# A change to a kernel

A Trainium2 kernel in raw Bass. Each change is traced through the code before it is run; then its result is given, and at the end why.

## The inputs

From the reference program:

~~~python
D_MODEL = 1024
BATCH = 1
SEQ = 512
DEPTH = 1
MEM_LEN = 256
HEAD_DIM = 64
ATTN_WIDTH = D_MODEL // 2
N_Q_HEADS = ATTN_WIDTH // HEAD_DIM
N_KV_HEADS = N_Q_HEADS // 4
Q_PER_KV = N_Q_HEADS // N_KV_HEADS
WINDOW = 128
BLOCK = 128
CONV_CH = D_MODEL // 4
CONV_WIDTH = 31
MEM_WIDTH = D_MODEL // 4
N_MEM_HEADS = MEM_WIDTH // HEAD_DIM
MIX_WIDTH = ATTN_WIDTH + CONV_CH + MEM_WIDTH
ROPE_THETA = 500000.0
ROPE_DIM = HEAD_DIM // 4
D_FF = 256 * math.ceil(8 * D_MODEL / 3 / 256)
EPS = 1e-6
Q_COLS = N_Q_HEADS * HEAD_DIM
KV_COLS = N_KV_HEADS * HEAD_DIM
GLU_COLS = 2 * CONV_CH
MQ_COLS = N_MEM_HEADS * HEAD_DIM
IN_COLS = Q_COLS + 2 * KV_COLS + GLU_COLS + MQ_COLS
SPLITS = [Q_COLS, Q_COLS + KV_COLS, Q_COLS + 2 * KV_COLS, Q_COLS + 2 * KV_COLS + GLU_COLS]
DEPTH_2 = 2
N_MIXERS = 2
N_HEADS = 16
N_KV_HEADS_2 = 4
GROUP = N_HEADS // N_KV_HEADS_2
IDX_HEADS = 8
IDX_DIM = 64
TOPK_MAX = 256
Q_BLOCK = 128
ROPE_THETA_2 = 10000.0
CONV_WIDTH_2 = 3
NORM_EPS = 1e-6
def setup_inputs(seed=0):
    out = dict(first_inputs(seed))
    for name, value in second_inputs(seed + 1).items():
        if name != "x":
            out[name + "_2"] = value
    return out
def setup_inputs(seed=0):
    import zlib
    import numpy as np
    out = dict(_drawn_inputs(seed))
    spreads = {}
    factors = {'g_q': 7.972,
     'g_k': 7.877,
     'sinks': 64.0,
     'b_dw': 3.859,
     'g_conv_ln': 2.918,
     'b_conv_ln': 8.0,
     'g_mem': 8.0,
     'g_mq': 8.0,
     'g_mk': 8.0,
     'norm1_g_2': 4.602,
     'norm2_g_2': 7.299,
     'attn_q_norm_g_2': 8.0,
     'attn_k_norm_g_2': 8.0,
     'idx_k_ln_g_2': 8.0,
     'idx_k_ln_b_2': 8.0}
    for name, (base, spread) in spreads.items():
        noise = np.random.default_rng([zlib.crc32(name.encode()), seed]).standard_normal(out[name].shape)
        drawn = base * np.exp(spread * noise) if base else spread * noise
        out[name] = __import__('jax').numpy.asarray(drawn.astype(out[name].dtype))
    for name, factor in factors.items():
        out[name] = (out[name] * factor).astype(out[name].dtype)
    return out
~~~

## The kernel

This version passes the check below. Parts that the changes do not touch are left out, as marked.

~~~python
from contextlib import ExitStack
import math
import numpy as np
import concourse.bass as bass
from concourse import mybir
ALU = mybir.AluOpType
ACT = mybir.ActivationFunctionType
F32 = mybir.dt.float32
F32R = mybir.dt.float32r
BF16 = mybir.dt.bfloat16
I32 = mybir.dt.int32
AX_X = mybir.AxisListType.X
P = 128
T = 512
# ... lines 15 to 19 left out
TT = T // P
# ... lines 21 to 24 left out
LEAD = 3
# ... lines 26 to 29 left out
ADA = 512
# ... lines 31 to 60 left out
class Marks:
    def __init__(self, sem, keys):
        self.sem, self.keys, self.given = sem, list(keys), 0
        self.value = {k: n + 1 for n, k in enumerate(self.keys)}
        assert len(self.value) == len(self.keys)
    def at(self, key):
        assert self.keys[self.given] == key, (key, self.keys[self.given])
        self.given += 1
        return self.sem
def build(nc, A, out):
    ctx = ExitStack()
    with ctx:
        def sem(name):
            return ctx.enter_context(nc.semaphore(name))
# ... lines 75 to 91 left out
        (matsA, _, qnA, ropA, memx, mh_hi, mh_lo, qA, kA, vA, mq, mk, mv, _, glu, conv, sig, pA, pTA, hsA, hrA,
         ident16A, mask16A, qscA, qnsA, osbA) = stage_memory([
            ("matsA", NMATS, F32), ("roomA", 2 * P, F32), ("qnA", 2 * T, F32), ("ropA", 2 * T, F32), ("memx", KC * M, F32), ("mh_hi", KC * M, F32R), ("mh_lo", KC * M, F32R),
            ("qA", 4 * T, F32), ("kA", T, F32), ("vA", TT * 2 * HV, F32), ("mq", 2 * T, F32), ("mk", 2 * M, F32),
# ... lines 96 to 99 left out
        _, outA_lo, outA_hi = stage_memory([("under_outA", 4 * P, F32), ("outA_lo", KC * T, F32R), ("outA_hi", KC * T, F32R)])
        (matsB, _, qB, kB, vB, qi, ki, _, dmask, score, relu, pB, pTB, qnB, hsB, hrB, ropB, kraw,
         ident16B, mask16B, qscB, qnsB, osbB) = \
            stage_memory([
                ("matsB", NMATS, F32), ("roomB", 2 * P, F32), ("qB", 8 * T, F32), ("kB", 2 * T, F32), ("vB", TT * 4 * HV, F32),
                ("qi", 4 * T, F32), ("ki", T, F32), ("roomB2", 2 * T, F32), ("dmask", 9 * P, BF16),
                ("score", 9 * P, F32), ("relu", 2 * T, F32), ("pB", 4 * T, F32),
                ("pTB", 4 * T, F32), ("qnB", 2 * T, F32), ("hsB", 2 * T, F32), ("hrB", T, F32), ("ropB", 2 * T, F32),
                ("kraw", T, F32), ("ident16B", P, BF16), ("mask16B", 2 * P, BF16), ("qscB", 64, F32), ("qnsB", 64, F32),
                ("osbB", 4 * P, F32)])
        _, ada_turned = stage_memory([("under_turned", 42 * T, F32), ("ada_turned", ADA, F32)])
        _, raw2_hi, raw2_lo = stage_memory([("under_raw2", 28 * T, F32), ("raw2_hi", KC * T, F32R), ("raw2_lo", KC * T, F32R)])
        zc, _, c_sb, tap, y_hi, y_lo = stage_memory([
# ... lines 113 to 123 left out
        token_std = keep("token_std", TT)
        token_rstd = keep("token_rstd", TT)
# ... lines 126 to 131 left out
        wi = keep("wi", TT * 8)
        spare = keep("spare", 1)
        ada_four = keep("ada_four", ADA // P)
        ada_room = nc.dram_tensor("ada_room", (P, 4 * TT), F32).ap()
        ada_part, ada_back = wi[:, 0:4 * TT], wi[:, 4 * TT:8 * TT]
        tab_one, tab_two, tab_sin, tab_cos = (ada_raw[:, n * T:(n + 1) * T] for n in range(4))
        def bank(n):
            return ps[:, n * T:(n + 1) * T]
# ... lines 140 to 144 left out
        def f32(ap):
            return ap.bitcast(F32)
# ... lines 147 to 149 left out
        PAIRS_A = [("win", j, b) for j in range(4) for b in range(TT)] + [("mem", j, b) for j in range(2) for b in range(TT)]
        PAIRS_B = [("dsa", j, b) for b in range(TT) for j in range(8)]
        TILES_A = ["g0", "a0", "kA", "g1", "a1", "vA", "qA0", "qA1", "qA2", "qA3", "mq0", "mq1",
                   "mk0", "mk1", "mv0", "mv1"]
        TILES_B = ["ki", "wi", "qi0", "qi1", "qi2", "qi3", "vB0", "vB1", "kB0", "kB1"] + [f"qB{t}" for t in range(8)]
        first_job, at = {}, 0
        for stage, count in (("ffn0", UP_JOBS + DOWN_JOBS), ("mixA", len(TILES_A)), ("outA", KC),
                             ("ffn1", UP_JOBS + DOWN_JOBS), ("mixB", len(TILES_B)), ("outB", KC),
# ... lines 158 to 234 left out
        HEADS = [t for t in TILES_A + TILES_B if has_norm(t) or has_rope(t)]
# ... lines 236 to 238 left out
        def step_of_rope(t):
            if t == "ki":
                return 6
            at = (TILES_A if t in TILES_A else TILES_B).index(t)
# ... lines 243 to 246 left out
        ROPES = [t for tiles in (TILES_A, TILES_B) for m in range(len(tiles) + 4) for t in ropes_at(tiles, m)]
# ... lines 248 to 259 left out
        h_roped = Marks(sem("h_roped"), ROPES)
        def ring_of(t):
            mine = [u for u in RINGED if (u in TILES_A) == (t in TILES_A)]
            return mine, mine.index(t)
# ... lines 264 to 270 left out
        def turned(t):
            if t == "qB7":
# ... lines 273 to 281 left out
        def norm_columns(t, which):
            n = [u for u in NORMS if (u in TILES_A) == (t in TILES_A)].index(t)
            hr, count = (hrA if t in TILES_A else hrB), (2 * MT if t[:2] == "mk" else 2 * TT)
            return hr[:, which * 64 + n * 8:which * 64 + n * 8 + count]
        evac = Marks(sem("evac"), [t for t in TILES_A + TILES_B if is_token_major(t) or t == "ki" or t[0] == "g"])
        TURNED = [t for t in TILES_A + TILES_B if is_token_major(t)]
        v_turned = Marks(sem("v_turned"), TURNED)
        v_done = Marks(sem("v_done"), TURNED)
        def tile_bank(t):
            if t in TILES_B:
                return bank(TILES_B.index(t) % 4)
            m = TILES_A.index(t)
# ... lines 294 to 303 left out
        QUERIES = [t for t in TILES_A if is_query(t)], [t for t in TILES_B if is_query(t)]
        PAIRS = PAIRS_A + PAIRS_B
        HALVES = [pair + (half,) for pair in PAIRS for half in range(2)]
        GROUPS = [("a", n) for n in range(len(PAIRS_A) // 2)] + [("b", n) for n in range(len(PAIRS_B) // 2)]
# ... lines 308 to 311 left out
        def group_of(pair):
            return GROUPS[PAIRS.index(pair) // 2]
        def first_pair(group):
            return PAIRS[2 * GROUPS.index(group)]
        def group_places(low, group):
            kind, j, b = first_pair(group)
            turned = bank(7)[:, 0:2 * P]
            if kind == "dsa":
                return ((h_lo if low else h_hi)[:, j * T:(j + 2) * T].rearrange("p (k t) -> p k t", k=2)
                        [:, :, b * P:(b + 1) * P], turned.rearrange("p (k t) -> p k t", k=2))
            return (oA_lo if low else oA_hi)[j if kind == "win" else 6 + j][:, b * P:(b + 2) * P], turned
        def scores_of(pair, n):
            s = 2 * (PAIRS.index(pair) % 2)
            return ps[:, s * T:(s + 2) * T].rearrange("p (h k) -> p h k", h=2)[:, :, 0:n]
        def small2(what, pair):
            at = 4 * what + 2 * (PAIRS.index(pair) % 2)
            return small[:, at:at + 2]
        def small4(what, group):
            at = 16 + 16 * what + 4 * (GROUPS.index(group) % 4)
            return small[:, at:at + 4]
        u_score = Marks(sem("u_score"), PAIRS)
        u_masked = Marks(sem("u_masked"), [p for p in PAIRS if masked_by_dve(p)])
        u_max = Marks(sem("u_max"), PAIRS)
        u_scaled = Marks(sem("u_scaled"), [p for p in PAIRS if p[0] == "win"])
        u_negmax = Marks(sem("u_negmax"), PAIRS)
        u_exp = Marks(sem("u_exp"), HALVES)
        u_turned = Marks(sem("u_turned"), PAIRS)
        u_pt_act = Marks(sem("u_pt_act"), PAIRS)
        SINKS = [g for g in GROUPS if first_pair(g)[0] == "win"]
        s_shift = Marks(sem("s_shift"), [p for p in PAIRS if p[0] == "win"])
        s_exp = Marks(sem("s_exp"), SINKS)
        s_sum = Marks(sem("s_sum"), SINKS)
        o_out = Marks(sem("o_out"), GROUPS)
# ... lines 345 to 353 stand in the diff
        i_sum = Marks(sem("i_sum"), IDX)
        TOPS = []
        for b in range(1, TT):
            TOPS += [(b, "tri")] + [(b, r, s) for r in range(ROUNDS) for s in ("max", "take")] + [(b, "mask")]
        top = Marks(sem("top"), TOPS)
        ROUND_LIST = [(b, r) for b in range(1, TT) for r in range(ROUNDS)]
        TOPS_AT = {8: (0, 1), 9: (4, 1), 10: (5, 2), 11: (4, 1), 12: (0, 2), 13: (3, 0), 14: (3, 0), 15: (3, 0), 16: (3, 0),
                   17: (1, 0)}
        TOP_EARLY = sum(before + between for before, between in TOPS_AT.values())
        TAPS_AT = {2: 3, 3: 3, 4: 6, 5: 6, 6: 5, 7: 6, 8: 3, 9: 5, 10: 5, 11: 5, 12: 4}
        LATE_TAPS = 2 * CONV_A - sum(TAPS_AT.values())
        LEAVES_BANK = [CONV_A - 1, CONV_A - LATE_TAPS - 1]
        def index_slot(m, part):
            at = 4 * (m - 6) + 2 * part - 2
            return IDX[max(at, 0):at + 2] if 0 <= at < len(IDX) else []
        def index_step(m):
            return index_slot(m, 0) + index_slot(m, 1)
        starts = {1: 0, 2: 2 * P, 3: 5 * P}
        TAB = ["ang", "turns", "whole", "r1p", "r1", "r2p", "r2", "r3p", "r3", "clamp"]
        d_conv = Marks(sem("d_conv"), [(t, c) for c in range(2) for t in range(CONV_A)])
        d_misc = Marks(sem("d_misc"),
# ... lines 375 to 386 left out
        def query_column(pair):
            kind, j, b = pair
            return (j + 4 if kind == "mem" else j) * 2 * TT + b * 2
        def turned_and_kept(pair, pT, width):
            n, at = keys_of(pair), 2 * (PAIRS.index(pair) % 2) * width
# ... lines 392 to 396 left out
        def after(eng, marks, key):
            eng.wait_ge(marks.sem, marks.value[key])
# ... lines 399 to 403 left out
        def _(sp):
# ... lines 405 to 439 left out
            def swap_halves(t):
                if t in TILES_A:
                    sp.wait_ge(swaps_cleared, 1)
                if t in RINGED:
# ... lines 444 to 446 left out
                    if t == "qB7":
# ... lines 448 to 453 left out
                for head in range(0, P, HD):
                    for to, of in ((head, head + half), (head + half, head)):
                        sp.dma_start(turned(t)[to:to + half, :], straight(t)[of:of + half, :]).then_inc(rot_sem(t)[0], 16)
            def mixer(tiles, mix, last, weights):
                J = first_job[mix]
                for j in range(len(tiles) + KC):
                    if j < len(tiles):
                        width = KC * 8 if tiles[j] == "wi" else WT
                        if tiles is TILES_B and j in (4, 5):
# ... lines 463 to 466 left out
                    due = [t for t in tiles if has_rope(t) and j == tiles.index(t) + {"q": 7, "k": 10 if t == "ki" else 9}[t[0]]]
# ... lines 468 to 472 left out
            mixer(TILES_B, "mixB", "outB", "w_mix_b")
# ... lines 474 to 482 left out
        def _(pool):
# ... lines 484 to 506 left out
            def split(first):
# ... lines 508 to 510 left out
                for half in range(2):
                    at = slot * WT + half * WT // 2
                    low = pool.tensor_tensor(w_lo[:, at:at + WT // 2], w_raw[:, at:at + WT // 2],
                                             f32(w_hi[:, at:at + WT // 2]), ALU.subtract)
                low.then_inc(w_lo_done, 1)
            def tables(which, positions, freq, turn):
                pool.wait_ge(ada_sum_done, 8 * ADA_PER_FFN * turn + 4)
                if turn == 2:
                    after(pool, h_roped, "qA3")
# ... lines 520 to 531 left out
                pool.tensor_scalar(tab_two, tab_two, ROUNDER, None, ALU.subtract).then_inc(did("whole"), 1)
                for part, step, before in ((PI_A, "r1", "whole"), (PI_B, "r2", "r1"), (PI_C, "r3", "r2")):
                    stands(before)
                    pool.tensor_scalar(tab_sin, tab_two, part, None, ALU.mult).then_inc(did(step + "p"), 1)
                    stands(step + "p")
                    pool.tensor_tensor(tab_one, tab_one, tab_sin, ALU.subtract).then_inc(did(step), 1)
# ... lines 538 to 541 left out
            for j in range(LEAD):
                split(first_job["mixA"] + j)
            pool.wait_ge(x_done, 16)
            pool.memset(pTA[:, :], 0.0)
            pool.memset(pA[:, T:2 * T], 0.0).then_inc(swaps_cleared, 1)
            pool.dma_start(memx[:, :], A["mem"]).then_inc(stage_in, 16)
            pool.dma_start(matsA[:, :], A["mats"]).then_inc(stage_in, 16)
            def halve_memory(part, done, before):
                after(pool, g_misc, before)
                pool.tensor_tensor(qA[:, 0:part * M], qA[:, 0:part * M], qA[:, part * M:2 * part * M], ALU.add)\
                    .then_inc(g_misc.at(done), 1)
            for j in range(LEAD, len(TILES_A) + KC):
                split(first_job["mixA"] + j)
                if j == 5:
                    pool.wait_ge(stage_in, 32)
                    pool.tensor_tensor(qA[:, :], memx[:, :], memx[:, :], ALU.mult).then_inc(g_misc.at("mem_sq"), 1)
                    halve_memory(4, "mem_sum4", "mem_sq")
                if j == 6:
                    halve_memory(2, "mem_sum2", "mem_sum4")
                    halve_memory(1, "mem_sum", "mem_sum2")
                if j == 11:
                    after(pool, a_misc, "mem_hi")
# ... lines 564 to 569 stand in the diff
            for j in range(LEAD):
                split(first_job["mixB"] + j)
# ... lines 572 to 577 stand in the diff
                    after(pool, i_sum, (1, 5))
                if j == 11:
                    after(pool, i_sum, (2, 1))
                if 15 <= j <= 20:
                    after(pool, h_roped, f"qB{j - 15}")
                split(first_job["mixB"] + j)
            after(pool, h_roped, "qB7")
            ada_steps(2)
        @block.tensor
        def _(pe):
            def product(ready, dest, pairs, first, last):
                for n, ((s_hi, s_lo), (m_hi, m_lo)) in enumerate(pairs):
                    if ready:
                        ready(n)
                    pe.matmul(dest, s_hi, m_hi, start=first and n == 0, stop=False)
                    pe.matmul(dest, s_hi, m_lo, start=False, stop=False)
                    mm = pe.matmul(dest, s_lo, m_hi, start=False, stop=last and n == len(pairs) - 1)
                return mm
            def weights(first, k, width=P):
                at = (first % RING) * WT + k * width
                return w_hi[:, at:at + width], w_lo[:, at:at + width]
            def take(first, i=0, step=4):
                pe.wait_ge(w_lo_done, i * step + (first + 1 + RING))
            def moving(k, lo=0, width=T):
                return h_hi[:, k * T + lo:k * T + lo + width], h_lo[:, k * T + lo:k * T + lo + width]
            def norm_total(n):
                pe.wait_ge(ss_done, (KC + 1) * (n + 1))
                for b in range(TT):
                    mm = pe.matmul(bank(6)[:, b:b + 1], ssum[:, b * P:(b + 1) * P], ones[:, 0:1], start=True, stop=True)
                mm.then_inc(total_done, 1)
            def idle(count):
                for _ in range(count):
                    pe.matmul(bank(7)[:, 0:P], ones[:, :], ones[:, :], start=True, stop=True)
            def norm_spread(n):
# ... lines 612 to 614 left out
                for b in range(TT):
# ... lines 616 to 618 left out
            def first_two(js, n, pairs=1):
# ... lines 620 to 627 left out
                for pair in range(pairs):
                    last = pair == pairs - 1
# ... lines 630 to 644 left out
            def ffn(n):
                J = first_job[f"ffn{n}"]
                N = 2 * n
                def up(i, first=False, normed_first=None):
# ... lines 649 to 659 left out
                    for s in range(2 * RAW_PAIRS.get(N, 1) if first else 2 if normed_first == 0 else 0, 4):
# ... lines 661 to 663 left out
                        ready = (lambda k: pe.wait_ge(h_lo_done, N * KC + k + 1)) if s == normed_first else None
                        product(ready, bank(s), [(weights(J + s, k), moving(k)) for k in range(KC)], True, True)\
# ... lines 666 to 674 left out
                        c0, c1 = DOWN_CUTS[part], DOWN_CUTS[part + 1]
                        product(None, bank(4 + tile),
                                [(weights(js, c - c0), (chunk(hid_hi, c), chunk(hid_lo, c))) for c in range(c0, c1)],
                                part == 0, part == 3).then_inc(job_done, 1)
                up(0, True, 2)
                if n == 0:
                    up(1, False, 0)
                with pe.Fori(2 if n == 0 else 1, FC // 2) as i:
                    up(i)
                with pe.Fori(0, KC // 2) as i:
                    down(i)
            def project(stage, r, ready_sem, ready, hi, lo):
                J = first_job[stage]
                with pe.Fori(0, KC // 4) as i:
                    for s in range(4):
                        pe.wait_ge(x_done, i * 4 + (8 * r + s - 3))
                        take(J + s, i)
                        chunk_ready = (lambda k: pe.wait_ge(ready_sem, ready - KC + k + 1)) if s == 0 else None
                        product(chunk_ready, bank(s), [(weights(J + s, k), (hi[k], lo[k])) for k in range(KC)],
                                True, True)\
                            .then_inc(job_done, 1)
# ... lines 696 to 701 stand in the diff
                        mm.then_inc(job_done, 1)
            def out_rest(stage, r, hi, lo):
                J = first_job[stage]
                for s in range(2, KC):
                    pe.wait_ge(x_done, 8 * r + s - 3)
                    take(J + s)
                    product(None, bank(s % 4), [(weights(J + s, k), (hi[k], lo[k])) for k in range(KC)], True, True)\
                        .then_inc(job_done, 1)
            def freed(tiles, m):
                if m < 4:
                    return
                t = tiles[m - 4] if tiles is TILES_B else tiles[{4: 1, 5: 0}.get(m, m - 2)]
                if is_token_major(t):
                    after(pe, v_done if tiles is TILES_B else evac, t)
                elif t == "ki" or t[0] == "g":
                    after(pe, evac, t)
                elif t[0] == "a":
                    after(pe, glu_done, t)
                elif is_query(t) or t[:2] == "qi":
                    after(pe, h_scaled, t)
                else:
                    after(pe, h_gained, t)
            def tile_job(tiles, stage, m, n_norm, between):
# ... lines 725 to 727 left out
                ready = (lambda k: pe.wait_ge(h_lo_done, n_norm * KC + k + 1)) if m == 2 else None
# ... lines 729 to 732 left out
                for k in range(KC):
                    if ready:
                        ready(k)
# ... lines 736 to 746 left out
            def turn_tile(tiles, m):
# ... lines 748 to 752 left out
                rows, blocks = (8 if t == "wi" else P), (MT if t[:2] == "mv" else TT)
# ... lines 754 to 757 left out
            def head_sum(t, mats):
# ... lines 759 to 761 left out
                if is_query(t):
# ... lines 763 to 766 left out
                    q = QUERIES[t[1] == "B"].index(t)
                    for b in range(TT):
                        at = q * 2 * TT + b * 2
# ... lines 770 to 777 left out
                for b in range(MT if t[:2] == "mk" else TT):
# ... lines 779 to 782 left out
            def head_spread(t):
# ... lines 784 to 788 left out
                elif h_normed.value[t] > 1:
                    after(pe, h_normed, h_normed.keys[h_normed.value[t] - 2])
                rstd = norm_columns(t, 1)
                for b in range(MT if t[:2] == "mk" else TT):
# ... lines 793 to 797 left out
            def attention(pairs, score, turn, values, sums, std, beside_exp):
                for u in range(len(pairs) + 5):
                    if u == 2:
                        after(pe, a_misc, std)
                        after(pe, u_score, pairs[1])
                        idle(beside_exp)
                    if u < len(pairs):
                        score(pairs[u])
                    if 2 <= u < len(pairs) + 2:
                        turn(pairs[u - 2])
                    if 3 <= u < len(pairs) + 3:
                        values(pairs[u - 3])
                    if u >= 5 and u % 2 == 1:
                        group_turn(group_of(pairs[u - 4]))
                    sums(u)
            def pair_score(pair, q_of, k_of, ident, mask):
                X, n = PAIRS.index(pair), keys_of(pair)
                if X >= 2 and PAIRS[X - 2][0] in ("dsa", "win", "mem"):
                    after(pe, u_exp, PAIRS[X - 2] + (1,))
                to = scores_of(pair, n)
                for half in range(2):
                    rows = slice(half * HD, (half + 1) * HD)
                    mm = pe.matmul(to[:, half, :], q_of(rows), k_of(rows), start=True, stop=mask is None)
                if mask is not None:
                    for half in range(2):
                        mm = pe.matmul(to[:, half, :], ident, mask, start=False, stop=True)
# ... lines 824 to 830 left out
            def pair_turn(pair, p, width, mats):
                X, n = PAIRS.index(pair), keys_of(pair)
                if X >= 1:
                    kept_before(PAIRS[X - 1])
                for half, to in enumerate(turned_places(pair)):
                    after(pe, u_exp, pair + (half,))
                    at = (2 * (X % 2) + half) * width
                    for c in range(n // P):
                        mm = pe.transpose(to[:, c * P:(c + 1) * P], p[:, at + c * P:at + (c + 1) * P], mats[:, 0:P])
                mm.then_inc(u_turned.at(pair), 1)
            def kept_before(pair):
                after(pe, u_pt_act, pair)
            def pair_values(pair, pT, width, values_of):
                X, n = PAIRS.index(pair), keys_of(pair)
                group = group_of(pair)
                G = GROUPS.index(group)
                kept_before(pair)
                if X % 2 == 0 and G >= 1:
                    after(pe, o_norm, GROUPS[G - 1])
                for half in range(2):
                    at = (2 * (X % 2) + half) * width
                    slot = 2 * (X % 2) + half
                    vs = values_of(half)
                    for c, v in enumerate(vs):
                        mm = pe.matmul(bank(6)[:, slot * HV:(slot + 1) * HV], pT[:, at + c * P:at + (c + 1) * P], v,
                                       start=c == 0, stop=c == len(vs) - 1)
                if X % 2 == 1:
                    mm.then_inc(o_out.at(group), 1)
            def group_turn(group):
# ... lines 860 to 866 stand in the diff
                    mm = pe.transpose(bank(7)[:, c * P:(c + 1) * P], osb[:, at:at + P], mats[:, 0:P])
                mm.then_inc(o_turned.at(group), 1)
            pe.wait_ge(job_done, RING)
            idle(30)
            pe.wait_ge(prep, 1)
            ffn(0)
            first_two(first_job["mixA"], 1)
            pe.wait_ge(stage_in, 32)
            def betweenA(m, part):
                if part == 0 and m >= 2 and TILES_A[m - 2] in h_normed.value:
                    head_spread(TILES_A[m - 2])
                if part == 0 and is_token_major(TILES_A[m - 1]):
                    turn_tile(TILES_A, m - 1)
                if part == 0 and has_norm(TILES_A[m - 1]):
                    head_sum(TILES_A[m - 1], matsA)
                if part == 0 and m == 6:
                    after(pe, g_misc, "mem_sum")
                    for q in range(MT):
                        mm = pe.matmul(bank(7)[:, 64 + q:65 + q], qA[:, q * P:(q + 1) * P], ones[:, 0:1],
                                       start=True, stop=True)
                    mm.then_inc(p_misc.at("mem_total"), 1)
# ... lines 888 to 897 left out
            def sumsA(u):
# ... lines 899 to 903 left out
                if LATE_TAPS + 9 <= u < LATE_TAPS + 9 + TT:
# ... lines 905 to 908 left out
                    if b == TT - 1:
                        mm.then_inc(p_misc.at("conv_var"), 1)
                if u == len(PAIRS_A) + 2:
                    out_chunk("outA", 0, oA_hi, oA_lo, ("a", 1), True)
                    after(pe, d_misc, "conv_rstd")
                    for b in range(TT):
# ... lines 915 to 920 left out
            def scoreA(pair):
                kind, j, b = pair
                if PAIRS_A.index(pair) == 1:
                    after(pe, d_conv, (LEAVES_BANK[1], 1))
                if b == 0 and kind == "win":
                    after(pe, h_roped, f"qA{j}")
# ... lines 927 to 955 left out
            def index_pair(pair):
                I = IDX.index(pair[0])
                if I == 0:
                    after(pe, h_roped, "ki")
                if pair[0][0] == 1:
                    after(pe, h_roped, f"qi{pair[0][1] // 2}")
# ... lines 962 to 967 left out
            def betweenB(m, part):
                if part == 0 and m == 5:
                    head_spread("ki")
                if part == 0 and TILES_B[m - 2] in h_normed.value and m > 4:
                    head_spread(TILES_B[m - 2])
# ... lines 973 to 976 left out
                if part == 1 and m == 3:
                    turn_tile(TILES_B, 1)
                if part == 0 and is_token_major(TILES_B[m - 1]) and m > 2:
                    turn_tile(TILES_B, m - 1)
                if part == 0 and has_norm(TILES_B[m - 1]):
                    head_sum(TILES_B[m - 1], matsB)
# ... lines 983 to 986 left out
            for m in range(2, len(TILES_B)):
                tile_job(TILES_B, "mixB", m, 3, betweenB)
            betweenB(len(TILES_B), 0)
            def scoreB(pair):
                _, j, b = pair
                n = (b + 1) * P
                if b == 0:
                    after(pe, h_roped, f"qB{j}")
# ... lines 995 to 1000 left out
            def valuesB(pair):
                _, j, b = pair
                pair_values(pair, pTB, T, lambda half: [vB[:, ((j // 4) * 2 * TT + 2 * q + half) * HV:
                                                           ((j // 4) * 2 * TT + 2 * q + half + 1) * HV]
# ... lines 1005 to 1010 left out
            after(pe, h_scaled, "qB7")
# ... lines 1012 to 1020 left out
            for i in range(2):
                for q in range(0 if i else 2, 12):
                    ready = (lambda k: pe.wait_ge(h_lo_done, 5 * KC + k + 1)) if (i, q) == (0, 2) else None
                    pe.wait_ge(role_done[(q - 4) % 3], i * 4 + ((q - 4) // 3 + 3))
                    take(J + q, i, 12)
                    product(ready, bank(q % 4), [(weights(J + q, k), moving(k)) for k in range(KC)], True, True)\
# ... lines 1027 to 1030 left out
        def _(act):
            def split(first, i, step):
# ... lines 1033 to 1035 left out
                act.activation(chunk(w_hi, slot, WT), chunk(w_raw, slot, WT), ACT.Copy).then_inc(w_hi_done, 1)
            def lead(first, i=0, step=4):
                if first + LEAD < JOBS or step > 4:
                    split(first + LEAD, i, step)
# ... lines 1040 to 1044 left out
            def raw_high(j, gain, n=0):
                act.activation(raw_halves(n)[0][:, bass.ds(j * T, T)], x[:, bass.ds(j * T, T)], ACT.Copy, scale=gain[:, bass.ds(j, 1)])\
                    .then_inc(raw_hi_done, 1)
            def norm(n, shift):
                if n == 0:
                    split(RAW[n] + LEAD, 0, 4)
# ... lines 1051 to 1053 left out
                act.activation(token_std[:, :], bank(6)[:, 0:TT], ACT.Sqrt, bias=tiny[:, 0:1], scale=1.0 / D)\
                    .then_inc(std_done, 1)
                if n:
                    split(RAW[n] + LEAD, 0, 4)
# ... lines 1058 to 1078 left out
            def ffn(n, shift, next_gain=None):
                norm(2 * n, shift)
                J = first_job[f"ffn{n}"]
                def up(i, first=False):
                    for s in range(4):
# ... lines 1084 to 1086 left out
                        elif not (first and s == 0):
# ... lines 1088 to 1092 left out
                        elif first and s % 2 == 0 and u < RAW_PAIRS.get(2 * n, 0):
# ... lines 1094 to 1099 left out
                        elif s % 2 == 0:
# ... lines 1101 to 1103 left out
                        else:
                            act.wait_ge(hid_done, i * 2 + (F + 3))
                            act.activation(hid_hi[:, bass.ds(i * (2 * T) + u * T, T)], chunk(tmp, 2 + u), ACT.Copy)\
                                .then_inc(hid_hi_done, 1)
                def down(i, last):
                    for s in range(8):
                        if not (last and s >= 8 - LEAD):
                            split(J + UP_JOBS + s + LEAD, i, 8)
# ... lines 1112 to 1143 left out
            def head_scale(t, gain, dest):
                if t in RINGED and before_in_ring(t):
                    after(act, h_sin, before_in_ring(t))
                act.activation(dest, tile_bank(t), ACT.Copy, scale=gain).then_inc(h_scaled.at(t), 1)
            def head_gain(t, gain, dest):
# ... lines 1149 to 1151 left out
                act.activation(dest, tile_bank(t)[:, 0:W], ACT.Copy, scale=gain).then_inc(h_gained.at(t), 1)
            def keep_tile(t, m, dest, scale=1.0):
                after(act, v_turned, t)
                of = turn_bank(t)[:, 0:{"mv": M, "wi": TT * 8}.get(t[:2], T)]
                if t != "wi":
                    of = of.rearrange("p (h d) -> p h d", d=HD)
                act.activation(dest, of, ACT.Copy, scale=scale).then_inc(v_done.at(t), 1)
# ... lines 1159 to 1168 left out
                act.activation(std, bank(4)[:, at:at + std.shape[-1]], ACT.Sqrt, bias=tiny[:, 0:1], scale=1.0 / HD)\
                    .then_inc(h_std.at(t), 1)
            def exp_pair(pair, p, width, qsc):
                X, n = PAIRS.index(pair), keys_of(pair)
                after(act, u_negmax, pair)
                after_nth(act, u_turned, X - 2)
                q = query_column(pair)
                for half in range(2):
                    at = (2 * (X % 2) + half) * width
                    act.activation(p[:, at:at + n], scores_of(pair, n)[:, half, :], ACT.Exp,
                                   bias=small2(1, pair)[:, half:half + 1], scale=qsc[:, q + half:q + half + 1])\
                        .then_inc(u_exp.at(pair + (half,)), 1)
            def keep_turned(pair, pT, width):
                X, n = PAIRS.index(pair), keys_of(pair)
                after(act, u_turned, pair)
                after_nth(act, o_out, X // 2 - 1)
                act.activation(*turned_and_kept(pair, pT, width), ACT.Copy).then_inc(u_pt_act.at(pair), 1)
            def sink_exp(group):
                after(act, s_shift, PAIRS[2 * GROUPS.index(group) + 1])
                act.activation(small4(0, group), small4(0, group), ACT.Exp).then_inc(s_exp.at(group), 1)
            def group_high(group):
# ... lines 1190 to 1195 stand in the diff
                        keep_turned(pairs[u - 2], pT, width)
                    if u < len(pairs):
                        exp_pair(pairs[u], p, width, qsc)
                        if u % 2 and pairs[u][0] == "win":
                            sink_exp(group_of(pairs[u]))
                    if u >= 5 and u % 2 == 1:
                        group_high(group_of(pairs[u - 4]))
                    others(u)
            act.wait_ge(consts_in, 16)
            act.activation(c_act[:, :], col("c", 0, KC), ACT.Silu).then_inc(prep, 1)
            act.activation(sink8[:, :], col("sinks", 0, 8), ACT.Copy).then_inc(a_misc.at("sink8"), 1)
            def first_high(w):
                act.wait_ge(w_in[w], 16)
                act.activation(chunk(w_hi, w, WT), chunk(w_raw, w, WT), ACT.Copy).then_inc(w_hi_done, 1)
            first_high(0)
            for j in range(KC):
                act.wait_ge(x_in[j], 16)
                raw_high(j, col("g_ffn1", 0, KC))
                if j in (0, 4):
                    first_high(1 + j // 4)
                square_x(0, j, j % 2)
# ... lines 1217 to 1226 left out
            for m in range(2, len(TILES_A) + 1):
# ... lines 1228 to 1233 left out
                elif t == "kA":
                    head_gain(t, col("g_k"), straight(t))
                elif t[:2] == "mk":
                    head_gain(t, col("g_mk"), chunk(mk, int(t[2]), M))
                elif t in ("vA", "mv0", "mv1"):
# ... lines 1239 to 1242 left out
                    act.activation(features_of(t), tile_bank(t)[:, 0:T if t == "vA" else M], ACT.Copy)\
                        .then_inc(evac.at(t), 1)
                elif t == "g1":
# ... lines 1246 to 1251 left out
                if t == "vA":
                    keep_tile(t, m - 1, values_place(vA, 0, 2 * TT))
# ... lines 1254 to 1259 left out
                if m == 9:
                    after(act, d_misc, ("mem", KC - 1))
                    act.activation(mh_hi[:, :], memx[:, :], ACT.Copy).then_inc(a_misc.at("mem_hi"), 1)
                if m == 13:
                    query_std("A", 8 * len(QUERIES[0]))
            def conv_part(u):
# ... lines 1266 to 1269 left out
                if u == 25:
                    after(act, p_misc, "conv_var")
                    act.activation(hrA[:, 32:32 + TT], bank(5)[:, 0:TT], ACT.Sqrt, bias=tiny[:, 0:1], scale=1.0 / (2 * P))\
# ... lines 1273 to 1278 left out
                if u == 27:
                    for c in range(2):
                        after(act, a_misc, f"conv_y{c}")
                        act.activation(oA_hi[4 + c], chunk(conv, c), ACT.Copy).then_inc(g_hi.at(f"c{c}"), 1)
# ... lines 1283 to 1292 left out
            for m in range(2, len(TILES_B) + 1):
                t = TILES_B[m - 1]
# ... lines 1295 to 1299 left out
                elif t[:2] == "kB":
                    head_gain(t, col("g_k2"), straight(t))
                elif t == "wi":
# ... lines 1303 to 1305 left out
                else:
                    act.activation(features_of(t), tile_bank(t), ACT.Copy).then_inc(evac.at(t), 1)
                if m < len(TILES_B):
# ... lines 1309 to 1314 left out
                if t[:2] == "vB":
                    keep_tile(t, m - 1, values_place(vB, int(t[2]) * 2 * TT, 2 * TT))
# ... lines 1317 to 1320 left out
                for b, h in index_step(m):
                    n = (b + 1) * P
                    I = IDX.index((b, h))
# ... lines 1324 to 1334 left out
            for i in range(2):
                for q in range(12):
# ... lines 1337 to 1342 left out
                    elif role == 0:
                        act.wait_ge(job_done, i * 12 + (J + q + 1 + RING))
                        act.wait_ge(z_done, i * 4 + (l + 1))
                        act.activation(chunk(c_sb, l % 2), bank(q % 4), ACT.Copy).then_inc(c_done, 1)
                    if role == 2:
                        act.wait_ge(y_done, i * 4 + (l + 3))
                        act.activation(y_hi[:, bass.ds(i * (4 * T) + l * T, T)], chunk(tap, l % 2), ACT.Copy).then_inc(y_hi_done, 1)
# ... lines 1350 to 1352 left out
        def _(dve):
            def split(first, i=0, step=4):
                slot = first % RING
                dve.wait_ge(w_hi_done, i * step + (first + 1))
                dve.tensor_tensor(chunk(w_lo, slot, WT), chunk(w_raw, slot, WT), f32(chunk(w_hi, slot, WT)),
                                  ALU.subtract).then_inc(w_lo_done, 1)
            def lead(first, i=0, step=4):
                if first + LEAD < JOBS or step > 4:
                    split(first + LEAD, i, step)
# ... lines 1362 to 1374 left out
            def raw_low(r, j, gain):
                hi, lo = raw_halves(r)
                dve.wait_ge(raw_hi_done, j + (KC * r + 1))
                dve.scalar_tensor_tensor(lo[:, bass.ds(j * T, T)], x[:, bass.ds(j * T, T)], gain[:, bass.ds(j, 1)],
                                         f32(hi[:, bass.ds(j * T, T)]), ALU.mult, ALU.subtract).then_inc(raw_lo_done, 1)
# ... lines 1380 to 1391 left out
            def norm(n, gain, shift):
                if n == 0:
                    split(RAW[n] + LEAD)
                dve.wait_ge(std_done, n + 1)
                dve.reciprocal(token_rstd[:, :], token_std[:, :]).then_inc(rstd_done, 1)
                if n not in (0, 1, 3):
                    split(RAW[n] + LEAD)
# ... lines 1399 to 1410 left out
                for k in range(KC + 1):
# ... lines 1412 to 1420 left out
                    if k:
                        dve.wait_ge(h_hi_done, KC * n + k)
                        dve.scalar_tensor_tensor(chunk(h_lo, k - 1), chunk(tmp, (k - 1) % ring), shift[:, k - 1:k],
                                                 f32(chunk(h_hi, k - 1)), ALU.add, ALU.subtract)\
# ... lines 1425 to 1439 left out
            def ffn(n, gain, shift, gates, next_gain=None):
# ... lines 1441 to 1453 left out
                def hidden_low(i, u):
                    dve.wait_ge(hid_hi_done, i * 2 + (n * FC + u + 1))
                    at = bass.ds(i * (2 * T) + u * T, T)
                    dve.tensor_tensor(hid_lo[:, at], chunk(tmp, 2 + u), f32(hid_hi[:, at]), ALU.subtract)\
# ... lines 1458 to 1471 left out
                def up(i, modulation, first=False, totals=False):
                    for s in range(4):
# ... lines 1474 to 1476 left out
                        elif not (first and s == 0):
# ... lines 1478 to 1488 left out
                        elif raw and s % 2 == 0:
# ... lines 1490 to 1492 left out
                        elif raw:
# ... lines 1494 to 1506 left out
                        elif s % 2:
# ... lines 1508 to 1515 left out
                def down(i, last):
                    for s in range(8):
                        if last and n in (1, 2) and 8 - LEAD <= s < 10 - LEAD:
                            shift_through(2 * n + 1, s - (8 - LEAD))
                        if not (last and (n != 2 and s >= 8 - LEAD or s == 7)):
                            split(J + UP_JOBS + s + LEAD, i, 8)
# ... lines 1522 to 1528 left out
                        if last and n == 2 and s == 7:
                            split(J + UP_JOBS + s + LEAD, i, 8)
# ... lines 1531 to 1551 left out
            def project(stage, r, gates, next_gain):
                J = first_job[stage]
                clear_sum(r)
                for i in range(KC // 4):
                    for s in range(4):
                        if stage == "outC" or i * 4 + s + LEAD >= KC:
                            if i * 4 + s + LEAD == KC:
                                dve.wait_ge(w_lo_done, J + KC + RING)
                            if r >= 4 and i * 4 + s + LEAD in (KC, KC + 1):
                                shift_through(r, i * 4 + s + LEAD - KC)
# ... lines 1562 to 1587 left out
            def head_rope(t, rop, dest):
                before = ROPES.index(t) - 1
                after(dve, h_scaled if t in RINGED else h_normed, t)
                after_nth(dve, h_roped, before)
# ... lines 1592 to 1595 left out
                dve.tensor_tensor(dest, chunk(rop, 0), chunk(rop, 1), ALU.add).then_inc(h_roped.at(t), 1)
# ... lines 1597 to 1605 left out
            def pair_max(pair, qns):
# ... lines 1607 to 1623 left out
                group, second = group_of(pair), PAIRS.index(pair) % 2
# ... lines 1625 to 1629 left out
                dve.tensor_tensor(small4(0, group)[:, 2 * second:2 * second + 2], sink, shift, ALU.add)\
                    .then_inc(s_shift.at(pair), 1)
            def keep_turned(pair, pT, width):
                X = PAIRS.index(pair)
# ... lines 1634 to 1636 left out
            def group_norm(group, osb):
                G = GROUPS.index(group)
                out_ = bank(6)[:, 0:4 * HV].rearrange("p (u d) -> p u d", d=HV)
                total, inverse = small4(0, group), small4(1, group)
                after(dve, o_out, group)
                if first_pair(group)[0] == "win":
                    after(dve, s_exp, group)
                    dve.tensor_tensor(total, total, out_[:, :, HD:HV].rearrange("p u d -> p (u d)"), ALU.add)\
                        .then_inc(s_sum.at(group), 1)
                    after(dve, s_sum, group)
                    dve.reciprocal(inverse, total).then_inc(o_inv.at(group), 1)
                else:
                    dve.reciprocal(inverse, out_[:, :, HD:HV].rearrange("p u d -> p (u d)")).then_inc(o_inv.at(group), 1)
                after(dve, o_inv, group)
                after_nth(dve, o_turned, G - 2)
                dve.tensor_tensor(osb[:, (G % 2) * 2 * P:(G % 2 + 1) * 2 * P].rearrange("p (u d) -> p u d", d=HD),
                                  out_[:, :, 0:HD], inverse.unsqueeze(2).to_broadcast([P, 4, HD]), ALU.mult)\
                    .then_inc(o_norm.at(group), 1)
            def group_low(group):
                after(dve, g_hi, group)
                to, of = group_places(True, group)
                high, _ = group_places(False, group)
                dve.tensor_tensor(to, of, f32(high), ALU.subtract).then_inc(g_lo.at(group), 1)
            def attention(pairs, qns, pT, width, osb, others):
                for u in range(len(pairs) + 5):
                    if u < len(pairs):
# ... lines 1663 to 1669 stand in the diff
            dve.memset(tiny[:, 0:1], EPS).then_inc(w_lo_done, RING)
            dve.memset(tiny[:, 1:2], math.pi / 2).then_inc(hid_done, 2)
            dve.memset(top8[:, 5:6], 0.0).then_inc(hid_lo_done, 2)
            dve.memset(top8[:, 6:7], 0.0).then_inc(tap_done, 4)
            dve.memset(top8[:, 7:8], 0.0).then_inc(y_lo_done, 2)
            dve.memset(flat[:, 0:KC], 0.0).then_inc(ada_sum_done, 4)
            dve.memset(flat[:, KC:2 * KC], 0.5).then_inc(ada_turn_done, 1)
            dve.memset(flat[:, 2 * KC:3 * KC], 1.0).then_inc(ada_done, 1)
            dve.memset(top8[:, 0:1], 0.0).then_inc(x_done, KC)
            dve.memset(top8[:, 1:2], 0.0).then_inc(c_done, 2)
            dve.memset(top8[:, 2:3], 0.0).then_inc(z_done, 2)
            dve.memset(top8[:, 3:4], 0.0).then_inc(y_done, 2)
            none, half, whole = (flat[:, n * KC:(n + 1) * KC] for n in range(3))
            clear_sum(0)
            dve.wait_ge(consts_in, 16)
            split(0)
            for j in range(KC):
                raw_low(0, j, col("g_ffn1", 0, KC))
                if j in (0, 4):
                    split(1 + j // 4)
                sum_x(0, j, j % 2)
# ... lines 1691 to 1713 left out
            for m in range(2, len(TILES_A) + 1):
                t = TILES_A[m - 1]
                if t == "a0":
# ... lines 1717 to 1722 left out
                    ones_beside(vA, 2 * TT)
# ... lines 1724 to 1753 left out
            def conv_part(u):
# ... lines 1755 to 1764 left out
                if u == 26:
                    after(dve, a_misc, "conv_std")
                    dve.reciprocal(hrA[:, 64 + 32:64 + 32 + TT], hrA[:, 32:32 + TT]).then_inc(d_misc.at("conv_rstd"), 1)
# ... lines 1768 to 1771 left out
                if u == 28:
                    for c in range(2):
                        after(dve, g_hi, f"c{c}")
                        dve.tensor_tensor(oA_lo[4 + c], chunk(conv, c), f32(oA_hi[4 + c]), ALU.subtract)\
                            .then_inc(g_lo.at(f"c{c}"), 1)
# ... lines 1777 to 1786 left out
            def index_sum(b, h):
                n = (b + 1) * P
                I = IDX.index((b, h))
# ... lines 1790 to 1814 left out
            ones_beside(vB, 4 * TT).then_inc(d_misc.at("onesB"), 1)
            narrow("B", matsB, ident16B, mask16B)
            done = 0
            for m in range(2, len(TILES_B) + 1):
# ... lines 1819 to 1822 left out
                n = "ki" if m == 4 else TILES_B[m - 2]
# ... lines 1824 to 1827 left out
                for r in ropes_at(TILES_B, m):
                    head_rope(r, ropB, ki[:, :] if r == "ki" else
# ... lines 1830 to 1841 left out
            def topB(u):
                if u == 1:
                    head_rope("qB7", ropB, chunk(qB, 7))
# ... lines 1845 to 1854 left out
            for i in range(2):
                for q in range(12):
# ... lines 1857 to 1886 left out
                    if role == 2:
# ... lines 1888 to 1892 left out
                        dve.tensor_tensor(y_lo[:, at], y, f32(y_hi[:, at]), ALU.subtract).then_inc(y_lo_done, 1)
# ... lines 1894 to 1988 left out
~~~

## The check

Each version is built for the chip and then run in the instruction-level simulator with its race detector on. The run must end, and the outputs must be finite and agree with the reference within bounds. A version can fail by a data race, a semaphore race, a deadlock, NaN or inf, wrong values, a read of memory that it has not written, or a refusal by the build. The simulator fills memory that was never written with NaN and refuses most reads of bytes that still belong to an earlier tile.

## Change 1, to the kernel above

~~~diff
--- before.py
+++ after.py
@@ -345,9 +345,16 @@
         o_inv = Marks(sem("o_inv"), GROUPS)
         o_norm = Marks(sem("o_norm"), GROUPS)
         o_turned = Marks(sem("o_turned"), GROUPS)
+        def low_by_pool(group):
+            return group[0] == "b" and first_pair(group)[2] < TT - 1
+        def kept_turned(group):
+            at = (GROUPS.index(group) % 2) * T
+            return ropB[:, at:at + 2 * P]
+        g_kept = Marks(sem("g_kept"), [g for g in GROUPS if low_by_pool(g)])
+        g_low = Marks(sem("g_low"), [g for g in GROUPS if low_by_pool(g)])
         G_ORDER = GROUPS[:len(PAIRS_A) // 2] + ["c0", "c1"] + GROUPS[len(PAIRS_A) // 2:]
         g_hi = Marks(sem("g_hi"), G_ORDER)
-        g_lo = Marks(sem("g_lo"), G_ORDER)
+        g_lo = Marks(sem("g_lo"), [g for g in G_ORDER if not (g in GROUPS and low_by_pool(g))])
         IDX = [(b, h) for b in range(1, TT) for h in range(8)]
         i_score = Marks(sem("i_score"), IDX)
         i_relu = Marks(sem("i_relu"), IDX)
@@ -564,6 +571,14 @@
                     for k in range(4):
                         low = pool.tensor_tensor(chunk(mh_lo, k), chunk(memx, k), f32(chunk(mh_hi, k)), ALU.subtract)
                     low.then_inc(mem_low, 1)
+            def turned_lows():
+                for group in GROUPS:
+                    if low_by_pool(group):
+                        after(pool, g_kept, group)
+                        to, _ = group_places(True, group)
+                        high, _ = group_places(False, group)
+                        kept = kept_turned(group).rearrange("p (k t) -> p k t", k=2)
+                        pool.tensor_tensor(to, kept, f32(high), ALU.subtract).then_inc(g_low.at(group), 1)
             after(pool, h_roped, "qA3")
             ada_steps(1)
             tables("tabB", "positions_2", col("freq_b"), 2)
@@ -572,6 +587,8 @@
             pool.wait_ge(x_done, 32)
             pool.dma_start(matsB[:, :], A["mats"]).then_inc(stage_in, 16)
             for j in range(LEAD, len(TILES_B) + KC):
+                if j == len(TILES_B) + LEAD:
+                    turned_lows()
                 if j == 9:
                     after(pool, h_roped, "qi3")
                 if j == 10:
@@ -696,6 +713,8 @@
             def out_chunk(stage, k, hi, lo, ready, first=False, last=False):
                 J = first_job[stage]
                 after(pe, g_lo, ready)
+                if ready == ("b", 12):
+                    after(pe, g_low, ("b", 11))
                 for s in range(2):
                     mm = product(None, bank(s), [(weights(J + s, k), (hi[k], lo[k]))], first, last)
                     if last:
@@ -860,7 +879,9 @@
                 G = GROUPS.index(group)
                 osb, mats = (osbA, matsA) if group[0] == "a" else (osbB, matsB)
                 after(pe, o_norm, group)
-                if G >= 1:
+                if G >= 1 and low_by_pool(GROUPS[G - 1]):
+                    after(pe, g_kept, GROUPS[G - 1])
+                elif G >= 1:
                     after(pe, g_lo, GROUPS[G - 1])
                 for c in range(2):
                     at = (2 * (G % 2) + c) * P
@@ -1190,6 +1211,13 @@
                 after(act, o_turned, group)
                 to, of = group_places(False, group)
                 act.activation(to, of, ACT.Copy).then_inc(g_hi.at(group), 1)
+                if low_by_pool(group):
+                    if group == ("b", 0):
+                        after(act, h_roped, "qB7")
+                    before = [g for g in GROUPS[:GROUPS.index(group)] if low_by_pool(g)]
+                    if len(before) >= 2:
+                        after(act, g_low, before[-2])
+                    act.activation(kept_turned(group), bank(7)[:, 0:2 * P], ACT.Copy).then_inc(g_kept.at(group), 1)
             def attention(pairs, p, width, pT, qsc, others):
                 for u in range(len(pairs) + 5):
                     if 2 <= u < len(pairs) + 2:
@@ -1663,7 +1691,7 @@
                         pair_max(pairs[u], qns)
                     if u >= 4 and u % 2 == 0 and u - 4 < len(pairs):
                         group_norm(group_of(pairs[u - 4]), osb)
-                    if u >= 6 and u % 2 == 0:
+                    if u >= 6 and u % 2 == 0 and not low_by_pool(group_of(pairs[u - 6])):
                         group_low(group_of(pairs[u - 6]))
                     others(u)
             dve.memset(ones[:, :], 1.0).then_inc(job_done, RING)
~~~

### Trace

**Step 1. The hunks.**
- 345: adds `low_by_pool` and `kept_turned` (first 256 columns of each half of `ropB`), semaphores `g_kept` and `g_low`, and shortens the key list of `g_lo`.
- 564: adds `turned_lows` on Pool. It reads `ropB` and `h_hi`, writes `h_lo`, increments `g_low`.
- 572: calls it at `j == len(TILES_B) + LEAD`.
- 696: `out_chunk` waits on `g_low` for ("b",11) when `ready` is ("b",12).
- 860: `group_turn` waits on `g_kept` instead of `g_lo` before rewriting bank 7.
- 1190: ScalarE copies bank 7 into `kept_turned`.
- 1663: VectorE skips `group_low` for the moved groups.

**Step 2. Which groups move.** `PAIRS_A` has 16 + 8 = 24 pairs, so 12 groups. `PAIRS_B` has 32 pairs with b outermost, so 16 groups, and group ("b", n) has b = n // 4, j = 2(n % 4). `first_pair(group)[2] < 3` holds for n = 0 to 11. Groups 12 to 15 stay on VectorE. The global index of ("b",0) is 12, hence even.

**Step 3. Mark order.** `Marks.at` asserts order. `g_kept` is taken in `group_high` as ScalarE visits groups 0 to 11, and `g_low` in the loop over `GROUPS`; both follow their lists. `g_lo` now holds a0..a11, c0, c1, b12..b15, and VectorE still visits those in that sequence. Could a printed line look up a removed key? `group_turn` guards with `low_by_pool(GROUPS[G - 1])`: ("b",0) looks up a11, ("b",13) looks up b12, both present. The outB calls of `out_chunk` are left out. Chunks 0 and 1 hold all four blocks only once ("b",12) is done, so a key of 12 or above fits the algorithm.

**Step 4. Shapes and legality.** `kept_turned` is [128, 256] fp32 in SBUF. ScalarE reads `bank(7)[:, 0:2 * P]`, also [128, 256], which it may do. On Pool, `kept` becomes [128, 2, 128], and `to` and `high` are [128, 2, 128] slices of `h_lo` and `h_hi`. Pool cannot touch PSUM, according to the Trainium skill's "PSUM — Partial Sum Buffer". The code takes only `to` from `group_places(True, group)` and discards `turned`, so no operand is in PSUM. An fp32 copy keeps the value, so kept minus high is the same low half as before.

**Step 5. Slots of `ropB`.** ("b",0) uses columns 0..255, ("b",1) uses 512..767, ("b",2) uses 0..255 again. At ("b",2), `before` is [b0, b1] and `before[-2]` is b0, the same slot. At ("b",11) it is b9, also the same slot. The reuse wait therefore matches parity at both ends.

**Step 6. Earlier users of `ropB`.** `head_rope` ends with a VectorE add reading both chunks and incrementing `h_roped`; the last B tile roped is qB7, in `topB(1)`. ScalarE waits `h_roped` for "qB7" before the first kept copy, and later copies follow on that queue. Can this wait close a cycle? ScalarE's wait is at u = 5, while VectorE ropes at u = 1, and pair 7's score already needs that rope. No cycle arises from VectorE.

**Step 7. Does Pool block something that qB7 needs?** Pool stops before `split` of offset 21 until g_kept b0, which needs qB7 roped, which needs SP's swap. SP swaps qB7 at j = 17 + 7 = 24, near the load of weight 24. Slots in loops with step 4 are fixed by `first % RING`, and LEAD = 3 needs a slot ahead, so RING is 4. Load 24 replaces the raw weight of offset 20, whose low half Pool splits at j = 20, before the new block. Load 25 would need offset 21, but comes after the swap. The SP wait itself is left out; with this ring the margin is exact and sufficient.

**Step 8. Does Pool reach the block?** Split 20 needs the high half of offset 20. ScalarE's tile loop acts for `m < len(TILES_B)`, last m = 17, and 17 + LEAD = 20. That precedes attention. The partial products in `out_chunk` use `J + s` with s = 0, 1, offsets 18 and 19, already split. Offset 21 is first consumed in `out_rest` at s = 3, after attention. So Pool may wait through group b11, and `turned_lows` lets ScalarE's `g_low` waits pass one by one.

**Step 9. Bank 7.** For ("b",1) PE waits g_kept b0. Both ScalarE reads of bank 7, high then kept, precede that increment on one strict FIFO queue, and the increment belongs to the later engine instruction. For ("b",12) it waits g_kept b11. VectorE no longer reads the bank for moved groups; for b12 it reads after g_hi and PE waits g_lo b12 before b13. No concurrent access to the bank is left.

**Step 10. `h_hi` read by Pool.** Pool waits only `g_kept`, not `g_hi`. Is the `h_hi` write visible? It is issued before the kept copy on ScalarE, and the FIFO order with the increment on the later instruction covers it. This is the thinnest ordering in the change, though not an open one.

**Step 11. `h_lo` written by Pool.** Its old readers are the mixB products on PE. The chain PE transpose → `o_turned` → ScalarE → `g_kept` → Pool puts the write after them, since PE matmuls complete in program order. New readers are the outB products: the first wait on ("b",12) also waits `g_low` at value 12, covering all moved groups, and later PE products follow in queue. Other blocks' halves come through `g_lo`.

**Step 12. Later overlays of `ropB`.** `raw2_lo` starts at 36T and `ada_turned` at 42T; `ropB` begins near 38T plus NMATS, so overlap with `raw2_lo` is likely. Raw halves follow finished outB jobs, hence follow the `g_low` wait. `ada_steps(2)` follows split 25 on Pool, whose high half needs the slot of job 21, an `out_rest` job. That too is behind `g_low`. The bodies are left out, but the chain holds in the printed order.

**Step 13. Waits removed.** VectorE loses `after(dve, g_hi, group)` for 12 groups. `osb` reuse keeps its own `o_turned` wait, and bank 6 keeps `o_out` and `o_norm`. PE loses g_lo for these groups; bank 7 was what that wait guarded. Parts of `pair_max` are left out, yet score slots are tied by `u_exp` of X − 2. Two more semaphores against the 256 on the core, of which some are reserved, cannot be totalled from the printed part.

**Step 14. Weighing.** No fault was followed to a failure. The riskiest new access is the kept copy into `ropB` together with Pool's read; `after(act, h_roped, "qB7")` and `after(act, g_low, before[-2])` close it. The remaining doubt is unseen SP waits and hidden `g_lo` lookups. The forecast is that the version will pass.

Verdict before the run: it passes the check (chance of passing: 80 in 100).

### Result

The version passed the check. It also gave the right result on a Trainium2 chip.

## Why change 1 passed

A near version deadlocked:

~~~text
DeadlockException: Deadlock detected!
simulate(): machine quiescent with 9 timeline(s) still parked — deadlock:
  Core 0: ACT waits for PL, PL waits for ACT.
  The program has branches, so an instruction said to be still to come may never run.
  Core 0: ACT is stuck at I-8123 (Activation, kernel.py:1217): g_low (Sem196) is 0 and must be >= 1. PL I-1278 (TensorTensor, kernel.py:598) would add 1, but comes 16 instructions after I-1257, where PL is stuck; 11 more instructions would add to it.
[cut]
~~~

From that version to this one:

~~~diff
--- before.py
+++ after.py
@@ -572,4 +572,12 @@
                         low = pool.tensor_tensor(chunk(mh_lo, k), chunk(memx, k), f32(chunk(mh_hi, k)), ALU.subtract)
                     low.then_inc(mem_low, 1)
+            def turned_lows():
+                for group in GROUPS:
+                    if low_by_pool(group):
+                        after(pool, g_kept, group)
+                        to, _ = group_places(True, group)
+                        high, _ = group_places(False, group)
+                        kept = kept_turned(group).rearrange("p (k t) -> p k t", k=2)
+                        pool.tensor_tensor(to, kept, f32(high), ALU.subtract).then_inc(g_low.at(group), 1)
             after(pool, h_roped, "qA3")
             ada_steps(1)
@@ -580,4 +588,6 @@
             pool.dma_start(matsB[:, :], A["mats"]).then_inc(stage_in, 16)
             for j in range(LEAD, len(TILES_B) + KC):
+                if j == len(TILES_B) + LEAD:
+                    turned_lows()
                 if j == 9:
                     after(pool, h_roped, "qi3")
@@ -590,11 +600,4 @@
                 split(first_job["mixB"] + j)
             after(pool, h_roped, "qB7")
-            for group in GROUPS:
-                if low_by_pool(group):
-                    after(pool, g_kept, group)
-                    to, _ = group_places(True, group)
-                    high, _ = group_places(False, group)
-                    kept = kept_turned(group).rearrange("p (k t) -> p k t", k=2)
-                    pool.tensor_tensor(to, kept, f32(high), ALU.subtract).then_inc(g_low.at(group), 1)
             ada_steps(2)
         @block.tensor
~~~

The change could most easily have deadlocked on where Pool computes the low halves. ScalarE, at ("b", 2), runs `after(act, g_low, before[-2])`, which needs the low half of ("b", 0). Only `turned_lows` on Pool gives it.

`if j == len(TILES_B) + LEAD:` calls it at j = 18 + 3 = 21, before the split of offset 21. The offsets up to 20 are split by then. Offsets 18 and 19 feed the partial products, and offset 21 is first used in `out_rest` at s = 3. Pool can therefore stay in `turned_lows` until `g_kept` reaches ("b", 11).

The near version had the same subtractions after the whole loop, behind the splits of offsets 21 to 25 and `after(pool, h_roped, "qB7")`. Its message shows ACT stuck with `g_low` at 0 where 1 is needed, and PL stuck at I-1257, 16 instructions before I-1278, which would add it. PL's own wait is not named. Likely it is a split waiting for a high half that ScalarE makes only after attention.

The message states the cycle. The rule comes from the code: each queue runs in program order, so the low halves must stand before any Pool wait that ScalarE satisfies later.

The trace in hindsight. Steps 7 and 8 decided it: they place the call before split 21 and show that split 20 needs nothing later. Step 14 names the copy into `ropB` as the riskiest access, but the near version broke on Pool's queue position, which those two steps had already closed. Step 7's "so RING is 4" is inferred, since the constant is not printed. Step 8's high half at 17 + 3 = 20 rests on left-out lines, as do the `ada_steps` and raw-half orders of step 12. The clean run settles, for the simulator, the unseen SP waits, hidden `g_lo` lookups, the semaphore total and the order of Pool's `h_hi` read in step 10. The separate chip run gave the right result.

To carry over. When work moves to another engine that hands a buffer back through a semaphore, list what stands before it on the new queue and check that none of it needs something that the engine waiting for that semaphore does only later than that wait.
